# A change to a kernel

A Trainium2 kernel in Tile. Each change is traced through the code before it is run; then its result is given, and at the end why.

## The inputs

From the reference program:

~~~python
D_MODEL = 1024
BATCH = 1
SEQ = 256
DEPTH = 1
MEM_TOKENS = 256
GRID_W = 64
Q_BLOCK = 128
ROPE_THETA = 10000.0
A_HEADS = 8
A_KV_HEADS = 2
A_GROUP = A_HEADS // A_KV_HEADS
A_HEAD_DIM = D_MODEL // 16
D_A = A_HEADS * A_HEAD_DIM
B_HEADS = 4
B_HEAD_DIM = D_MODEL // 16
B_VDIM = 2 * B_HEAD_DIM
D_B = B_HEADS * B_VDIM
D_MIX = D_A + D_B
A_Q_COLS = A_HEADS * A_HEAD_DIM
A_KV_COLS = A_KV_HEADS * A_HEAD_DIM
B_QK_COLS = B_HEADS * 2 * B_HEAD_DIM
B_V_COLS = B_HEADS * B_VDIM
D_IN_PROJ = A_Q_COLS + 2 * A_KV_COLS + 2 * B_QK_COLS + B_V_COLS
IN_SPLITS = (A_Q_COLS,
             A_Q_COLS + A_KV_COLS,
             A_Q_COLS + 2 * A_KV_COLS,
             A_Q_COLS + 2 * A_KV_COLS + B_QK_COLS,
             A_Q_COLS + 2 * A_KV_COLS + 2 * B_QK_COLS)
MEM_HEADS = 4
MEM_HEAD_DIM = D_MODEL // MEM_HEADS
N_EXPERTS = 32
TOP_K = 4
D_FF = D_MODEL
SWIGLU_LIMIT = 7.0
SWIGLU_ALPHA = 1.702
DEEPNORM_ALPHA = (2.0 * DEPTH) ** 0.25
LN_EPS = 1e-5
RMS_EPS = 1e-6
def setup_inputs(seed: int = 0) -> dict:
    key = jax.random.key(seed)
    ks = jax.random.split(key, 32)
    L, D, E, F = DEPTH, D_MODEL, N_EXPERTS, D_FF
    def nrm(k, shape, std):
        return std * jax.random.normal(k, shape, jnp.float32)
    def gain(k, shape):
        return 1.0 + nrm(k, shape, 0.02)
    return {
        'x': nrm(ks[0], (BATCH, SEQ, D), 1.0),
        'mem': nrm(ks[1], (BATCH, MEM_TOKENS, D), 1.0),
        'w_in': nrm(ks[2], (L, D, D_IN_PROJ), D ** -0.5),
        'a_q_norm': gain(ks[3], (L, A_HEAD_DIM)),
        'a_k_norm': gain(ks[4], (L, A_HEAD_DIM)),
        'b_lambda_q1': nrm(ks[5], (L, B_HEAD_DIM), 0.1),
        'b_lambda_k1': nrm(ks[6], (L, B_HEAD_DIM), 0.1),
        'b_lambda_q2': nrm(ks[7], (L, B_HEAD_DIM), 0.1),
        'b_lambda_k2': nrm(ks[8], (L, B_HEAD_DIM), 0.1),
        'b_subln': gain(ks[9], (L, B_VDIM)),
        'w_mix_out': nrm(ks[10], (L, D_MIX, D), D_MIX ** -0.5 * DEEPNORM_BETA),
        'ln1_g': gain(ks[11], (L, D)),
        'ln1_b': nrm(ks[12], (L, D), 0.02),
        'w_mem_q': nrm(ks[13], (L, D, D), D ** -0.5),
        'w_mem_kv': nrm(ks[14], (L, D, 2 * D), D ** -0.5),
        'w_mem_out': nrm(ks[15], (L, D, D), D ** -0.5 * DEEPNORM_BETA),
        'ln2_g': gain(ks[16], (L, D)),
        'ln2_b': nrm(ks[17], (L, D), 0.02),
        'w_router': nrm(ks[18], (L, D, E), D ** -0.5),
        'b_router': nrm(ks[19], (L, E), 0.01),
        'w_e_gate': nrm(ks[20], (L, E, D, F), D ** -0.5),
        'b_e_gate': nrm(ks[21], (L, E, F), 0.02),
        'w_e_up': nrm(ks[22], (L, E, D, F), D ** -0.5),
        'b_e_up': nrm(ks[23], (L, E, F), 0.02),
        'w_e_down': nrm(ks[24], (L, E, F, D), F ** -0.5 * DEEPNORM_BETA),
        'b_e_down': nrm(ks[25], (L, E, D), 0.02),
        'ln3_g': gain(ks[26], (L, D)),
        'ln3_b': nrm(ks[27], (L, D), 0.02),
    }
def setup_inputs(seed=0):
    import zlib
    import numpy as np
    out = dict(_drawn_inputs(seed))
    spreads = {}
    factors = {'a_q_norm': 8.0,
     'a_k_norm': 8.0,
     'b_lambda_q1': 8.0,
     'b_subln': 5.462,
     'b_router': 3.294,
     'b_e_gate': 8.0,
     'b_e_up': 8.0,
     'b_e_down': 6.496,
     'ln3_g': 2.801,
     'ln3_b': 3.118}
    for name, (base, spread) in spreads.items():
        noise = np.random.default_rng([zlib.crc32(name.encode()), seed]).standard_normal(out[name].shape)
        drawn = base * np.exp(spread * noise) if base else spread * noise
        out[name] = jnp.asarray(drawn.astype(out[name].dtype))
    for name, factor in factors.items():
        out[name] = (out[name] * factor).astype(out[name].dtype)
    return out
~~~

## The kernel

This version passes the check below. Parts that the changes do not touch are left out, as marked.

~~~python
import math
from contextlib import ExitStack
import numpy as np
import concourse.bass as bass
import concourse.tile as tile
from concourse import mybir
from concourse.bass import ds
from concourse._compat import with_exitstack
F32 = mybir.dt.float32
F32R = mybir.dt.float32r
BF = mybir.dt.bfloat16
I32 = mybir.dt.int32
U32 = mybir.dt.uint32
AF = mybir.ActivationFunctionType
OP = mybir.AluOpType
# ... lines 16 to 18 left out
D = 1024
# ... lines 20 to 25 left out
LIMIT = 7.0
SWI = 1.702
GRID_W = 64
THETA = 10000.0
NSTATIC = 2
SCAP = 64
CAPS = [192, 128, 96, 96, 96, 96] + [64] * 10 + [32] * 14
# ... lines 33 to 43 stand in the diff
    t = np.arange(NTOK)
    def cs(pos, dim):
        inv = np.float32(THETA) ** (-np.arange(0, dim, 2, dtype=np.float32) / np.float32(dim))
        ang = pos.astype(np.float32)[:, None] * inv.astype(np.float32)[None, :]
        return np.cos(ang).astype(np.float32), np.sin(ang).astype(np.float32)
    cr, sr = cs(t // GRID_W, 32)
    cc, sc = cs(t % GRID_W, 32)
    cb, sb = cs(t, 64)
    tab = np.concatenate([cr, cr, cc, cc, -sr, sr, -sc, sc, cb, cb, -sb, sb], axis=1)
    return np.ascontiguousarray(tab.astype(np.float32))
def jobs_of(cap):
    out, base = [], 0
    while cap - base >= 64:
        out.append((base, 64))
        base += 64
    if cap > base:
        out.append((base, cap - base))
    return out
@with_exitstack
def layer(ctx, tc, a, out):
    nc = tc.nc
# ... lines 65 to 113 stand in the diff
        return [add_load(v[:, 4 * i:4 * i + 4, c0:c0 + 512], 4) for i in range(2)]
    w_in = a["w_in"][0]
    L_aq = half_loads(w_in, 0)
    L_akv = [add_load(w_in.rearrange("(k p) c -> p k c", p=128)[:, :, 512:768], 8)]
    L_bq = half_loads(w_in, 768)
    L_bk = half_loads(w_in, 1280)
    L_bv = half_loads(w_in, 1792)
    w_kv = a["w_mem_kv"][0]
    L_mk = [half_loads(w_kv, 0), half_loads(w_kv, 512)]
    L_mv = [half_loads(w_kv, 1024)]
    L_mix = [half_loads(a["w_mix_out"][0], 0), half_loads(a["w_mix_out"][0], 512)]
    L_mv.append(half_loads(w_kv, 1536))
    L_q = [half_loads(a["w_mem_q"][0], 0), half_loads(a["w_mem_q"][0], 512)]
    L_o = [half_loads(a["w_mem_out"][0], 0), half_loads(a["w_mem_out"][0], 512)]
# ... lines 128 to 131 left out
    def expert_loads(get_e):
        res = []
        for j, v in enumerate((wg_v, wu_v, wd_v)):
            for i in range(4):
                def src(v=v, i=i):
# ... lines 137 to 140 left out
                res.append(add_load(src, 2))
        return res
    L_e = []
    for e in range(NSTATIC):
        L_e.append(expert_loads(lambda e=e: e))
    for r in ORDER:
        box = {}
        def get_e(r=r, box=box):
            if "v" not in box:
                box["v"] = nc.values_load(ids_i[0:1, r:r + 1], engines=[SP], min_val=0, max_val=NE - 1)
            return box["v"]
        L_e.append(expert_loads(get_e))
    ident = cst.tile([128, 128], F32)
# ... lines 154 to 172 stand in the diff
    gk = core.tile([128, 64], F32)
    nc.scalar.dma_start(gq, a["a_q_norm"].to_broadcast([128, 64]))
    nc.scalar.dma_start(gk, a["a_k_norm"].to_broadcast([128, 64]))
    lams = core.tile([128, 4, 64], F32)
    for i, n in enumerate(("b_lambda_q1", "b_lambda_k1", "b_lambda_q2", "b_lambda_k2")):
        nc.scalar.dma_start(lams[:, i, :], a[n].to_broadcast([128, 64]))
    rows = core.tile([40, 128], F32)
    for i, n in enumerate(("ln1_g", "ln1_b", "ln2_g", "ln2_b")):
        nc.scalar.dma_start(rows[8 * i:8 * i + 8, :], a[n].rearrange("o (k p) -> (o k) p", p=128))
    nc.scalar.dma_start(rows[32:33, :], a["b_subln"])
    wr = cst.tile([128, 8, NE], F32)
# ... lines 184 to 196 stand in the diff
    eps_rms = cst.tile([128, 1], F32)
    V.memset(eps_rms, RMS_EPS)
    iota = cst.tile([128, 256], F32)
    G.iota(iota, pattern=[[1, 256]], base=-64, channel_multiplier=0, allow_small_or_imprecise_dtypes=True)
    tri = cst.tile([128, 2, 256], BF)
    G.memset(tri, 1.0)
    for c in range(2):
        G.affine_select(tri[:, c, :], tri[:, c, :], pattern=[[1, 256]], compare_op=OP.is_gt, fill=0.0,
                        base=-128 * c, channel_multiplier=-1)
    for c in range(2):
        G.affine_select(tri[:, c, :], tri[:, c, :], pattern=[[1, 256]], compare_op=OP.not_equal, fill=512.0,
                        base=-128 * c, channel_multiplier=-1)
# ... lines 209 to 211 left out
    for j in range(3):
        G.iota(ecol[32 * j:32 * j + 32, :], pattern=[[0, 1]], base=0, channel_multiplier=1,
# ... lines 214 to 217 left out
    V.scalar_tensor_tensor(keyc0, capc, 64.0, ecol, op0=OP.mult, op1=OP.add)
    sub512 = cst.tile([96, 1], F32)
    V.tensor_scalar(sub512, capc, 512.0, None, op0=OP.add)
    erow = cst.tile([96, NE], F32)
    G.iota(erow, pattern=[[1, NE]], base=0, channel_multiplier=0, allow_small_or_imprecise_dtypes=True)
# ... lines 223 to 230 left out
    while r0 < NE:
        cap = CAPS[r0] if r0 < len(CAPS) else 0
        r1 = r0
        while r1 < NE and (CAPS[r1] if r1 < len(CAPS) else 0) == cap:
# ... lines 235 to 241 left out
    V.tensor_reduce(nlam[:, 0:2], lprod, axis=AX.X, op=OP.add)
    S.activation(nlam[:, 0:2], nlam[:, 0:2], AF.Exp)
# ... lines 244 to 254 left out
    def transposes(dst, src, evac, bk_):
        for k0 in range(0, 8, 2):
            p = bk_()
            pv = p.rearrange("p (k t) -> p k t", k=2)
            for k in range(2):
                for c in range(2):
                    T.transpose(pv[:, k, 128 * c:128 * c + 128], src[:, c, 128 * (k0 + k):128 * (k0 + k) + 128], ident)
            evac(dst, pv, k0)
    def put(dst, sl, pv):
        S.copy(dst[0][:, sl, :], pv)
# ... lines 265 to 285 stand in the diff
        return act.tile([128, 512], F32, name="t512", tag="t512", bufs=T512)
    def rope(ps, ct, st, nh, hd, dst, perm8=False):
        v = ps.rearrange("p (h d) -> p h d", d=64)
        cosb = ct[:, None, :].to_broadcast([128, nh, 64])
        tc_ = t512()
        V.tensor_tensor(tc_[:, 0:nh * 64].rearrange("p (h d) -> p h d", d=64), v, cosb, op=OP.mult)
        ts_ = t512()
        half = hd // 2
        nr = 64 // hd
        if nr == 1:
            x = ps.rearrange("p (h t i) -> p h t i", t=2, i=half)
# ... lines 297 to 300 left out
        else:
            x = ps.rearrange("p (h r t i) -> p h r t i", r=nr, t=2, i=half)
            d = ts_[:, 0:nh * 64].rearrange("p (h r t i) -> p h r t i", r=nr, t=2, i=half)
            sv = st.rearrange("p (r t i) -> p r t i", r=nr, t=2)
            for t in range(2):
                V.tensor_tensor(d[:, :, :, t, :], x[:, :, :, 1 - t, :],
                                sv[:, None, :, t, :].to_broadcast([128, nh, nr, half]), op=OP.mult)
        if perm8:
            f = lambda t: t.rearrange("p (g j d) -> p g j d", g=2, d=64)
# ... lines 310 to 322 stand in the diff
    G.memset(kTB[64:128, :, 0, :], 0.0)
    G.memset(kTB[0:64, :, 1, :], 0.0)
    ssq = act.tile([128, 2, 10], F32)
# ... lines 326 to 344 stand in the diff
        S.activation(sq, pq[c], AF.Square)
        V.tensor_reduce(ssq[:, c, 0:8], sq.rearrange("p (h d) -> p h d", d=64), axis=AX.X, op=OP.add)
        sk = tmp(128, "sk")
        S.activation(sk, pkv[c][:, 0:128], AF.Square)
        V.tensor_reduce(ssq[:, c, 8:10], sk.rearrange("p (h d) -> p h d", d=64), axis=AX.X, op=OP.add)
    qA, kA = [], []
    for c in range(2):
        q = t512()
        rope(pq[c], tabq[:, c, 0:64], tabq[:, c, 64:128], 8, 32, q, True)
        k = tmp(128, "kro")
        rope(pkv[c][:, 0:128], tabk[:, c, 0:64], tabk[:, c, 64:128], 2, 32, k)
        S.copy(vA[:, c, :], pkv[c][:, 128:256])
        qA.append(q)
        kA.append(k)
    S.activation(rst, ssq, AF.Sqrt, bias=eps_rms, scale=1.0 / 64)
# ... lines 360 to 362 left out
    for c in range(2):
        kn = tmp(128, "kn")
        V.tensor_tensor(kn.rearrange("p (h d) -> p h d", d=64), kA[c].rearrange("p (h d) -> p h d", d=64),
                        rst[:, c, 8:10].unsqueeze(2).to_broadcast([128, 2, 64]), op=OP.mult)
        kA[c] = kn
    p = bank()
    for c in range(2):
        T.transpose(p[:, 128 * c:128 * c + 128], kA[c], ident)
    S.copy(kTA[0:64, 0, :], p[0:64, 0:256])
    S.copy(kTA[64:128, 1, :], p[64:128, 0:256])
    for j0 in range(0, 4, 2):
        p = bank()
        pv = p.rearrange("p (j t) -> p j t", j=2)
        for j in range(2):
            for c in range(2):
                T.transpose(pv[:, j, 128 * c:128 * c + 128],
                            qA[c][:, 128 * (j0 + j):128 * (j0 + j) + 128], ident)
        V.tensor_copy(qTA[:, j0:j0 + 2, :], pv)
    def softmax_parts(p, nsc, scale_aps, scale_imm):
        mx = tmp(2, "mx", 4)
        V.tensor_reduce(mx, p.rearrange("p (h s) -> p h s", h=2), axis=AX.X, op=OP.max)
# ... lines 384 to 386 left out
        for i in range(2):
            if scale_aps is not None:
# ... lines 389 to 392 left out
            S.activation(e[:, 256 * i:256 * i + 256], p[:, 256 * i:256 * i + 256], AF.Exp, bias=nb[:, i:i + 1],
                         scale=scale_aps[i] if scale_aps is not None else scale_imm, accum_out=sm[:, i:i + 1])
# ... lines 395 to 397 left out
    def transpose_p(parts):
        p = bank()
        pv = p.rearrange("p (k t) -> p k t", k=2)
        for c in range(2):
            for k in range(2):
                T.transpose(pv[:, k, 128 * c:128 * c + 128], parts[c][:, 128 * k:128 * k + 128], ident)
        pt = act.tile([128, 2, NTOK], F32, name="pt", tag="pt", bufs=PTS)
# ... lines 405 to 411 stand in the diff
        for c in range(2):
            p = bank()
            T.matmul(p, qTA[:, j, 128 * c:128 * c + 128], kTA.rearrange("p h t -> p (h t)"), start=True, stop=True)
            e, rs = softmax_parts(p, nsq[:, c, j:j + 5:4], [scq[:, c, j:j + 1], scq[:, c, j + 4:j + 5]], None)
            for i in range(2):
                V.tensor_scalar(e[:, 256 * i:256 * i + 256], e[:, 256 * i:256 * i + 256], rs[:, i:i + 1], None, op0=OP.mult)
            pr.append(e)
        for i in range(2):
            PT[j + 4 * i] = transpose_p([pr[0][:, 256 * i:256 * i + 256], pr[1][:, 256 * i:256 * i + 256]])
        if j % 2:
            for i in (j // 2, j // 2 + 2):
                p = bank()
# ... lines 424 to 427 left out
                                 PT[2 * i + u][:, k, :], start=(k == 0), stop=(k == 1))
                put(OT, slice(i, i + 1), p[:, 0:256].unsqueeze(1))
    p = bank()
    T.transpose(p[:, 0:33], rows[0:33, :], ident[0:33, 0:33])
    cols = act.tile([128, 33], F32)
    V.tensor_copy(cols, p[:, 0:33])
    g08 = act.tile([128, 1], F32)
# ... lines 435 to 444 stand in the diff
        done(2)
    for j0 in range(0, 4, 2):
        p = bank()
        pv = p.rearrange("p (j t) -> p j t", j=2)
        for j in range(2):
            for c in range(2):
                T.transpose(pv[:, j, 128 * c:128 * c + 128], bq[c][:, 128 * (j0 + j):128 * (j0 + j) + 128], ident)
        V.tensor_copy(qTB[:, j0:j0 + 2, :], pv)
    for j0 in range(0, 4, 2):
        p = bank()
        pv = p.rearrange("p (j t) -> p j t", j=2)
        for j in range(2):
            for c in range(2):
# ... lines 458 to 471 stand in the diff
        for c in range(2):
            p = bank()
            T.matmul(p, qTB[:, hh, 128 * c:128 * c + 128], kTB[:, hh].rearrange("p h t -> p (h t)"), start=True, stop=True)
            e, rs = softmax_parts(p, None, None, 0.125)
            lr = tmp(1, "lr", 4)
            V.tensor_scalar(lr, rs[:, 1:2], lam, None, op0=OP.mult)
            V.tensor_scalar(e[:, 256:512], e[:, 256:512], lr, None, op0=OP.mult)
            V.scalar_tensor_tensor(e[:, 0:256], e[:, 0:256], rs[:, 0:1], e[:, 256:512], op0=OP.mult, op1=OP.subtract)
            pr.append(e)
        PTB.append(transpose_p([pr[0][:, 0:256], pr[1][:, 0:256]]))
    sB = act.tile([128, 2, 4], F32)
    ob = []
    for c in range(2):
        p = bank()
# ... lines 486 to 490 left out
        S.activation(sq, p, AF.Square)
        V.tensor_reduce(sB[:, c, :], sq.rearrange("p (h d) -> p h d", d=128), axis=AX.X, op=OP.add)
        ob.append(p)
    S.activation(sB, sB, AF.Sqrt, bias=eps_rms, scale=1.0 / 128)
    V.reciprocal(sB, sB)
    onat = []
    for c in range(2):
# ... lines 498 to 500 left out
        onat.append(o)
    for j0 in range(0, 4, 2):
        p = bank()
        pv = p.rearrange("p (j t) -> p j t", j=2)
        for j in range(2):
            for c in range(2):
                T.transpose(pv[:, j, 128 * c:128 * c + 128], onat[c][:, 128 * (j0 + j):128 * (j0 + j) + 128], ident)
# ... lines 508 to 532 stand in the diff
            for h in range(2):
                V.scalar_tensor_tensor(r[:, 512 * h:512 * h + 512], base[c][:, 512 * h:512 * h + 512], ALPHA,
                                       ps_of(c, h), op0=OP.mult, op1=OP.add)
                V.bn_stats(st[:, h, :], r[:, 512 * h:512 * h + 512])
            mv = act.tile([128, 2], F32, name="mv", tag="mv", bufs=2)
            V.bn_aggr(mv, st)
            sd = act.tile([128, 1], F32, name="sd", tag="sd", bufs=2)
            S.activation(sd, mv[:, 1:2], AF.Sqrt, bias=eps_ln)
            V.reciprocal(sd, sd)
            V.tensor_scalar(r, r, mv[:, 0:1], sd, op0=OP.subtract, op1=OP.mult)
            zs.append(r)
        return zs
# ... lines 545 to 554 stand in the diff
    def zT(dst, zs, gi):
        for k0 in range(0, 8, 2):
            p = bank()
            pv = p.rearrange("p (k t) -> p k t", k=2)
            for k in range(2):
                for c in range(2):
                    T.transpose(pv[:, k, 128 * c:128 * c + 128], zs[c][:, 128 * (k0 + k):128 * (k0 + k) + 128], ident)
            for k in range(2):
                kk = k0 + k
                gc_, bc_ = cols[:, gi + kk:gi + kk + 1], cols[:, gi + 8 + kk:gi + 9 + kk]
                if isinstance(dst, list):
                    t = act.tile([128, 256], F32, name="zt", tag="zt", bufs=2)
                    V.tensor_scalar(t, pv[:, k, :], gc_, bc_, op0=OP.mult, op1=OP.add)
                    S.copy(dst[0][:, kk, :], t)
                    V.tensor_tensor(dst[1][:, kk, :], t, dst[0].bitcast(F32)[:, kk, :], op=OP.subtract)
                elif k:
# ... lines 571 to 602 stand in the diff
    for x_, n in enumerate(("b_e_gate", "b_e_up")):
        b = b3[x_]
        o = keep.tile([96, D], BF, name=n + "3")
        G.tensor_copy(o, b)
        G.tensor_tensor(b, b, o, op=OP.subtract)
        G.tensor_copy(o[32:64, :], b[32:64, :])
        G.tensor_copy(o[64:96, :], b[64:96, :])
        G.tensor_tensor(b[64:96, :], b[64:96, :], o[64:96, :], op=OP.subtract)
# ... lines 611 to 617 stand in the diff
            p = bank()
            for i in range(2):
                for k in range(2):
                    jb = 2 * (2 * hp + i) + k
                    T.matmul(p[:, 256 * i:256 * i + 256], QTM[:, jb, 128 * c:128 * c + 128], KTM[:, jb, :],
                             start=(k == 0), stop=(k == 1))
# ... lines 624 to 626 left out
            pr.append(e)
        for i in range(2):
            h = 2 * hp + i
            pt = transpose_p([pr[0][:, 256 * i:256 * i + 256], pr[1][:, 256 * i:256 * i + 256]])
            p = bank()
            for b in range(2):
                for k in range(2):
                    T.matmul(p[:, 256 * b:256 * b + 256], VM[:, k, 256 * h + 128 * b:256 * h + 128 * b + 128],
# ... lines 635 to 645 stand in the diff
        e_.tensor_tensor(t, z2[c], lnb[:, 0, :], op=OP.mult)
        e_.tensor_tensor(x2[:, c, :].rearrange("t (k p) -> t p k", k=8), t.rearrange("t (p k) -> t p k", k=8),
                         lnb[:, 1, :].rearrange("t (p k) -> t p k", k=8), op=OP.add)
    lt = bank()
    for k in range(8):
        T.matmul(lt[0:NE, 0:NTOK], wr[:, k, :], X2T[:, k, :], start=(k == 0), stop=(k == 7))
    lts = t512()[0:NE, 0:NTOK]
    S.activation(lts, lt[0:NE, 0:NTOK], AF.Identity, bias=br)
    lg = bank()
    for c in range(2):
        T.transpose(lg[:, NE * c:NE * c + NE], lts[:, 128 * c:128 * c + 128], ident[0:NE, 0:NE])
# ... lines 657 to 667 left out
    G.iota(er128, pattern=[[1, NE]], base=0, channel_multiplier=0, allow_small_or_imprecise_dtypes=True)
# ... lines 669 to 672 left out
    V.tensor_reduce(mask, hit, axis=AX.X, op=OP.add)
# ... lines 674 to 677 left out
    V.tensor_tensor(ex, lgs, mx8[:, :, 0:1].to_broadcast([128, 2, NE]), op=OP.subtract)
    S.activation(ex, ex, AF.Exp)
    V.tensor_tensor(ex, ex, mask, op=OP.mult)
    es = late.tile([128, 2], F32)
    V.tensor_reduce(es, ex, axis=AX.X, op=OP.add)
    V.reciprocal(es, es)
    comb = late.tile([128, 2, NE], F32)
    V.tensor_tensor(comb, ex, es.unsqueeze(2).to_broadcast([128, 2, NE]), op=OP.mult)
    pp = bank()
# ... lines 687 to 689 left out
    V.tensor_scalar(posT, pp[0:NE, 0:NTOK], sub512[0:NE, :], None, op0=OP.subtract)
    pc = bank()
# ... lines 692 to 695 left out
    keyc = keep.tile([96, 1], F32)
    V.tensor_scalar(keyc, pc[0:96, 0:1], keyc0, None, op0=OP.subtract)
    keyr = late.tile([96, NE], F32)
    V.tensor_tensor(keyr, pc[0:96, 8:8 + NE], keyr0, op=OP.subtract)
    gtm = late.tile([96, NE], F32)
    rank = late.tile([96, 1], F32)
    V.tensor_scalar(gtm, keyr, keyc, 0.0, op0=OP.is_gt, op1=OP.add, accum_out=rank)
# ... lines 703 to 705 left out
    pi = bank()
    T.matmul(pi[0:1, 0:NE], ecol[0:NE, :], perm[0:NE, 0:NE], start=True, stop=True)
    V.tensor_copy(ids_i, pi[0:1, 0:NE])
    ct_ = bank()
    for c in range(2):
        T.transpose(ct_[0:NE, 128 * c:128 * c + 128], comb[:, c, :], ident)
    combT = keep.tile([128, NTOK], F32)
    G.memset(combT, 0.0)
    S.copy(combT[0:NE, :], ct_[0:NE, 0:NTOK])
    pos = cst.tile([128, 2, NC_], F32)
    cmb = cst.tile([128, 2, NC_], F32)
    for dst, src, eng in ((pos, posT, V.tensor_copy), (cmb, combT, S.copy)):
        p = bank()
        for c in range(2):
# ... lines 720 to 730 stand in the diff
        nc.scalar.dma_start(bd[0:NE, :], a["b_e_down"][0])
        Y = [[bank() for h in range(2)] for c in range(2)]
        for c in range(2):
            for h in range(2):
                T.matmul(Y[c][h], combT[:, 128 * c:128 * c + 128], bd[:, 512 * h:512 * h + 512], start=True, stop=False,
                         skip_group_check=True)
        fl = keep.tile([128, 2, NE], F32)
# ... lines 738 to 740 left out
        kcnt = keep.tile([NE, 1], F32)
        V.tensor_scalar(kcnt, keyc[0:NE, :], ecol[0:NE, :], 1.0 / 64, op0=OP.add, op1=OP.mult)
        pf = bank()
        T.matmul(pf[0:NE, 0:1], perm[0:NE, 0:NE], kcnt, start=True, stop=True)
        T.matmul(pf[0:NE, 1:2], perm[0:NE, 0:NE], ecol[0:NE, :], start=True, stop=True)
        T.transpose(pf[0:NE, 2:3], caprow[0:1, :], ident[0:1, 0:1])
        fcol = keep.tile([NE, 4], F32)
        V.tensor_copy(fcol[:, 0:3], pf[0:NE, 0:3])
        V.tensor_tensor(fcol[:, 3:4], fcol[:, 0:1], fcol[:, 2:3], op=OP.is_gt)
        tri32 = keep.tile([NE, NE], F32)
        G.memset(tri32, 1.0)
        G.affine_select(tri32, tri32, pattern=[[1, NE]], compare_op=OP.is_gt, fill=0.0, base=0, channel_multiplier=-1)
        T.matmul(pf[0:NE, 8:9], tri32, fcol[:, 3:4], start=True, stop=True)
        fpos = keep.tile([NE, 1], F32)
        V.tensor_copy(fpos, pf[0:NE, 8:9])
        wsel = keep.tile([NE, NE], F32)
        V.tensor_scalar(wsel, erow[0:NE, :], fpos, fcol[:, 3:4], op0=OP.is_equal, op1=OP.mult)
        ones32 = keep.tile([NE, 1], F32)
        V.memset(ones32, 1.0)
        pl = bank()
# ... lines 761 to 768 left out
    seq += [(r, jobs_of(CAPS[r]), L_e[NSTATIC + i], 64) for i, r in enumerate(ORDER)]
    groups, slot_of, at = [], {}, 0
    for x, (col, jobs, Ls, _) in enumerate(seq):
        for base, n in jobs:
            if at % n:
                raise AssertionError("slots")
            if at == 0:
                groups.append([])
            groups[-1].append((x, col, base, n, at))
            slot_of[x, base] = (len(groups) - 1, at)
            at = (at + n) % 128
    assert at == 0
    ready = {}
    def gather(g):
        if g >= len(groups) or g in ready:
            return
        oh = moe.tile([128, 2, 128], F32, name="oh")
        oc = moe.tile([128, 2, 128], F32, name="oc")
        for x, col, base, n, s0 in groups[g]:
            off = base if col >= NE else base + 64
            for c in range(2):
# ... lines 790 to 807 stand in the diff
        sc = moe.tile([128, 2, 128], F32, name="sc")
        S.copy(sc, p[:, 0:256].rearrange("p (c n) -> p c n", c=2))
        oa = moe.tile([128, D], F32, name="oa")
        ready[g] = (xgT, sc, oa)
    def scatter(g, last, Y):
        xgT, sc, oa = ready[g]
# ... lines 814 to 816 left out
    def gu(p, col, n, s0, xgT, b3_, ws):
        nb = 128 // n
        w = D // nb
# ... lines 820 to 822 left out
        for k in range(8):
            for t in range(nb):
                T.matmul(p[n * t:n * t + n, 0:w], xgT[:, k, s0:s0 + n], ws[k // 2][:, k % 2, w * t:w * t + w],
# ... lines 826 to 829 left out
    for x, (col, jobs, Ls, _) in enumerate(seq):
        wgs = [get(i) for i in Ls[0:4]]
        ts = []
        for base, n in jobs:
            g, s0 = slot_of[x, base]
            gather(g)
            p = pbank()
            pv = gu(p, col, n, s0, ready[g][0], bg3, wgs)
            w = pv.shape[1]
            gc = moe.tile([128, 512], F32, name="gc", bufs=3)
            V.tensor_scalar(gc[:, 0:w], pv, LIMIT, None, op0=OP.min)
            sg = moe.tile([128, 512], F32, name="sg")
            S.activation(sg[:, 0:w], gc[:, 0:w], AF.Sigmoid, scale=SWI)
            G.tensor_tensor(gc[:, 0:w], gc[:, 0:w], sg[:, 0:w], op=OP.mult)
            ts.append(gc)
# ... lines 845 to 850 left out
        wus = [get(i) for i in Ls[4:8]]
        hs = []
        for (base, n), gc in zip(jobs, ts):
            g, s0 = slot_of[x, base]
            p = pbank()
            pv = gu(p, col, n, s0, ready[g][0], bu3, wus)
            w = pv.shape[1]
            uc = moe.tile([128, 512], F32, name="uc")
            V.tensor_scalar(uc[:, 0:w], pv, LIMIT, -LIMIT, op0=OP.min, op1=OP.max)
            V.scalar_tensor_tensor(uc[:, 0:w], uc[:, 0:w], 1.0, gc[:, 0:w], op0=OP.add, op1=OP.mult)
            p = pbank()
            for j in range(w // 128):
                T.transpose(p[:, 128 * j:128 * j + 128], uc[:, 128 * j:128 * j + 128], ident)
            hT = moe.tile([128, 4, 128], F32, name="hT", bufs=3)
            S.copy(hT[:, 0:w // 128, :], p[:, 0:w].rearrange("p (j s) -> p j s", j=w // 128))
            hs.append(hT)
        done(4)
        wds = [get(i) for i in Ls[8:12]]
        for (base, n), hT in zip(jobs, hs):
            g, s0 = slot_of[x, base]
            oa = ready[g][2]
            nb = 128 // n
            w = D // nb
            p = pbank()
            for kk in range(8):
                b, j = divmod(kk, 8 // nb)
                for t in range(nb):
                    T.matmul(p[n * t:n * t + n, 0:w], hT[:, j, n * b:n * b + n], wds[kk // 2][:, kk % 2, w * t:w * t + w],
                             start=(kk == 0), stop=(kk == 7), skip_group_check=True)
            for t in range(nb):
                if t % 2:
                    V.tensor_copy(oa[s0:s0 + n, w * t:w * t + w], p[n * t:n * t + n, 0:w])
                else:
                    S.copy(oa[s0:s0 + n, w * t:w * t + w], p[n * t:n * t + n, 0:w])
            filled[g] += n
            if filled[g] == 128:
# ... lines 887 to 893 stand in the diff
        for h in range(2):
            V.scalar_tensor_tensor(
                res[c][:, 512 * h:512 * h + 512].rearrange("t (p k) -> t p k", k=8),
                x2[:, c, :].rearrange("t (k p) -> t p k", k=8)[:, 64 * h:64 * h + 64, :], ALPHA,
                Y[c][h].rearrange("t (p k) -> t p k", k=8), op0=OP.mult, op1=OP.add)
    nov = nc.values_load(flist[0:1, 0:1], min_val=0, max_val=NE)
    fslots = [rtile() for i in range(8)]
    with tc.For_i(0, nov) as i:
# ... lines 902 to 904 left out
        nc.sync.dma_start(fb[0:1, 0, :], a["b_e_gate"][0][ds(ev, 1), :])
        nc.sync.dma_start(fb[0:1, 1, :], a["b_e_up"][0][ds(ev, 1), :])
        on = moe.tile([1, 128], F32, name="on", bufs=1)
        V.memset(on, 1.0)
        cf = moe.tile([128, 2], F32, name="cf", bufs=1)
# ... lines 910 to 914 left out
        for c in range(2):
            for h in range(2):
                p = bank()
                for k in range(4):
                    T.transpose(p[:, 128 * k:128 * k + 128], x2[:, c, 512 * h + 128 * k:512 * h + 128 * k + 128], ident)
                V.tensor_copy(xT[:, c, 4 * h:4 * h + 4, :], p.rearrange("p (k s) -> p k s", k=4))
        def dense(v, lhs, bias, evac):
            ws = []
            for j in range(4):
                wv = fslots[4 + j].rearrange("p (k c) -> p k c", k=2)
                nc.sync.dma_start(wv, v[ds(ev, 1), :, 2 * j:2 * j + 2, :].rearrange("o p k c -> p (o k) c"))
                ws.append(wv)
            for c in range(2):
                for h in range(2):
                    p = pbank()
                    if bias is not None:
                        T.matmul(p, on, fb[0:1, bias, 512 * h:512 * h + 512], start=True, stop=False)
                    for k in range(8):
                        T.matmul(p, lhs[:, c, k, :], ws[k // 2][:, k % 2, 512 * h:512 * h + 512],
                                 start=(k == 0 and bias is None), stop=(k == 7))
                    evac(p, c, h)
        def ev_gate(p, c, h):
            gc = gcf[:, c, h, :]
            V.tensor_scalar(gc, p, LIMIT, None, op0=OP.min)
            sg = moe.tile([128, 512], F32, name="sg")
            S.activation(sg, gc, AF.Sigmoid, scale=SWI)
            V.tensor_tensor(gc, gc, sg, op=OP.mult)
        def ev_up(p, c, h):
            uc = moe.tile([128, 512], F32, name="uc")
            V.tensor_scalar(uc, p, LIMIT, -LIMIT, op0=OP.min, op1=OP.max)
            V.scalar_tensor_tensor(uc, uc, 1.0, gcf[:, c, h, :], op0=OP.add, op1=OP.mult)
            p2 = bank()
            for j in range(4):
                T.transpose(p2[:, 128 * j:128 * j + 128], uc[:, 128 * j:128 * j + 128], ident)
            S.copy(hTf[:, c, 4 * h:4 * h + 4, :], p2.rearrange("p (j s) -> p j s", j=4))
        def ev_down(p, c, h):
            V.scalar_tensor_tensor(res[c][:, 512 * h:512 * h + 512], p, cf[:, c:c + 1], res[c][:, 512 * h:512 * h + 512],
# ... lines 952 to 956 left out
    nc.scalar.dma_start(gb3[:, 0, :], a["ln3_g"].to_broadcast([128, D]))
    nc.scalar.dma_start(gb3[:, 1, :], a["ln3_b"].to_broadcast([128, D]))
    for c in range(2):
        r = res[c]
        st = moe.tile([128, 2, 6], F32, name="st3")
        for h in range(2):
            V.bn_stats(st[:, h, :], r[:, 512 * h:512 * h + 512])
        mv = moe.tile([128, 2], F32, name="mv3")
        V.bn_aggr(mv, st)
        sd = moe.tile([128, 1], F32, name="sd3")
        S.activation(sd, mv[:, 1:2], AF.Sqrt, bias=eps_ln)
        V.reciprocal(sd, sd)
        V.tensor_scalar(r, r, mv[:, 0:1], sd, op0=OP.subtract, op1=OP.mult)
        for h in range(2):
            s = slice(512 * h, 512 * h + 512)
# ... lines 972 to 974 left out
_INS = ['x', 'mem', 'w_in', 'a_q_norm', 'a_k_norm', 'b_lambda_q1', 'b_lambda_k1', 'b_lambda_q2',
        'b_lambda_k2', 'b_subln', 'w_mix_out', 'ln1_g', 'ln1_b', 'w_mem_q', 'w_mem_kv', 'w_mem_out',
        'ln2_g', 'ln2_b', 'w_router', 'b_router', 'w_e_gate', 'b_e_gate', 'w_e_up', 'b_e_up',
        'w_e_down', 'b_e_down', 'ln3_g', 'ln3_b']
def kernel(**inputs):
# ... lines 980 to 983 left out
    for name in _INS:
        v = np.ascontiguousarray(inputs[name])
        arrays[f"in_{name}"] = v
        args[name] = nc.dram_tensor(f"in_{name}", v.shape, mybir.dt.from_np(v.dtype), kind="ExternalInput").ap()
    v = rope_tables()
    arrays["in_tab"] = v
    args["tab"] = nc.dram_tensor("in_tab", v.shape, F32, kind="ExternalInput").ap()
    out = nc.dram_tensor("out_0", (1, NTOK, D), F32, kind="ExternalOutput").ap()
# ... lines 992 to 995 left out
~~~

## The check

Each version is built for the chip and then run in the instruction-level simulator with its race detector on. The run must end, and the outputs must be finite and agree with the reference within bounds. A version can fail by a data race, a semaphore race, a deadlock, NaN or inf, wrong values, a read of memory that it has not written, or a refusal by the build. The simulator fills memory that was never written with NaN and refuses most reads of bytes that still belong to an earlier tile. Tile gives a tile its slot at its first write; tiles of one tag take their slots in the order in which the code first writes them, while other ready work may be reordered; a deadlock over slots is found when the kernel is built. The race detector takes semaphore waits and drains, with what follows from them, as order. Queue order serves between TensorE's matmuls and transposes, except in the row-tile case below; on another engine it does not order a compute instruction's write after an earlier compute instruction's read, whatever the distance. It also counts as data races, when nothing orders them, two engines on one PSUM bank and 32-partition quadrant, reads included; two matmuls from different row tiles of one tiling mode into one bank and quadrant; and two Pool instructions in which different Q7 cores both read or both write the same 16 partitions, the cores being counted from each operand's start partition. A wait on an engine's compute instruction covers its earlier compute instructions. Most reads of SBUF or PSUM bytes last written under another tensor's name are refused, padding included.

## Change 1, to the kernel above

~~~diff
--- before.py
+++ after.py
@@ -33,11 +33,9 @@
 ORDER = [16, 17, 18, 19, 0, 20, 21, 1, 22, 23, 2, 24, 3, 25, 4, 26, 5, 27] + list(range(6, 16)) + [28, 29]
 assert sorted(ORDER) == list(range(NE - NSTATIC))
 NC_ = NE + NSTATIC
-RING = 7
-RING2 = 10
+SLOTS = 19
+RAW = 7
 PA = 3
-BIGS = 8
-HIS = 4
 T512 = 8
 PTS = 5
 def rope_tables():
@@ -65,49 +63,59 @@
     V, S, G, T = nc.vector, nc.scalar, nc.gpsimd, nc.tensor
     cst = ctx.enter_context(tc.tile_pool(name="cst", bufs=1))
     base = (nc.sbuf_base + 31) // 32 * 32
-    ctx.enter_context(nc.sbuf_tensor("arena", [128, 2048 * RING], F32))
-    slots = [nc.alloc_sbuf_tensor_at(f"w{i}", [128, 2048], F32, offset=base + 8192 * i).ap() for i in range(RING)]
-    slots_lo = [nc.alloc_sbuf_tensor_at(f"wlo{i}", [128, 2048], F32R, offset=base + 8192 * i).ap() for i in range(RING)]
+    ctx.enter_context(nc.sbuf_tensor("arena", [128, 2048 * SLOTS], F32))
+    def at(name, cols, dt, off):
+        return nc.alloc_sbuf_tensor_at(name, [128, cols], dt, offset=base + off).ap()
+    SW = [at(f"sw{i}", 2048, F32, 8192 * i) for i in range(SLOTS)]
+    SR = [at(f"sr{i}", 2048, F32R, 8192 * i) for i in range(SLOTS)]
+    SWH = [[at(f"swh{i}_{h}", 1024, F32, 8192 * i + 4096 * h) for h in range(2)] for i in range(SLOTS)]
+    SRH = [[at(f"srh{i}_{h}", 1024, F32R, 8192 * i + 4096 * h) for h in range(2)] for i in range(SLOTS)]
+    free = list(range(SLOTS))
+    def take():
+        return free.pop(0)
+    def give(*ss):
+        free.extend(ss)
     psum = ctx.enter_context(tc.tile_pool(name="psum", bufs=8 - PA, space=PSUM))
     psumA = ctx.enter_context(tc.tile_pool(name="psuma", bufs=PA, space=PSUM))
     def bank():
         return psum.tile([128, 512], F32, name="ps", tag="ps")
     def pbank():
         return psumA.tile([128, 512], F32, name="pa", tag="pa")
-    loads, state = [], {"emitted": 0, "used": 0}
-    free = list(range(RING))
+    loads, state = [], {"emitted": 0, "used": 0, "raw": RAW}
     def add_load(src, shape):
-        loads.append([src, shape, None])
+        loads.append([src, shape, None, None])
         return len(loads) - 1
     def pump():
-        while state["emitted"] < len(loads):
-            if not free:
-                return
+        while state["emitted"] < len(loads) and free and state["emitted"] - state["used"] < state["raw"]:
             ld = loads[state["emitted"]]
-            ld.append(free.pop(0))
-            w = slots[ld[3]]
+            ld[2] = take()
             src = ld[0]() if callable(ld[0]) else ld[0]
-            wv = w.rearrange("p (k c) -> p k c", k=ld[1])
-            nc.sync.dma_start(wv, src)
-            ld[2] = wv
+            nc.sync.dma_start(SW[ld[2]].rearrange("p (k c) -> p k c", k=ld[1]), src)
             state["emitted"] += 1
     def get(i):
         pump()
-        assert loads[i][2] is not None, i
-        return loads[i][2]
+        ld = loads[i]
+        assert ld[2] is not None, (i, free, state)
+        return SW[ld[2]].rearrange("p (k c) -> p k c", k=ld[1])
     def gets(i):
-        wv = get(i)
-        kn = wv.shape[1]
-        hi = hip.tile([128, 2048], F32R, name="hi", tag="hi").rearrange("p (k c) -> p k c", k=kn)
-        lo = slots_lo[loads[i][3]].rearrange("p (k c) -> p k c", k=kn)
+        pump()
+        kn, raw = loads[i][1], loads[i][2]
+        hi = take()
+        loads[i][3] = hi
+        res = []
         for h in range(2):
-            k = slice(h * kn // 2, (h + 1) * kn // 2)
-            S.copy(hi[:, k], wv[:, k])
-            V.tensor_tensor(lo[:, k], wv[:, k], hi.bitcast(F32)[:, k], op=OP.subtract)
-        return hi, lo
+            S.copy(SRH[hi][h], SWH[raw][h])
+            V.tensor_tensor(SRH[raw][h], SWH[raw][h], SRH[hi][h].bitcast(F32), op=OP.subtract)
+            for k in range(kn // 2):
+                c = 2048 // kn
+                res.append([SRH[hi][h][:, c * k:c * k + c], SRH[raw][h][:, c * k:c * k + c]])
+        return res
     def done(n=1):
         for i in range(n):
-            free.append(loads[state["used"]][3])
+            ld = loads[state["used"]]
+            give(ld[2])
+            if ld[3] is not None:
+                give(ld[3])
             state["used"] += 1
     def half_loads(w, c0):
         v = w.rearrange("(k p) c -> p k c", p=128)
@@ -154,19 +162,16 @@
     G.memset(ident, 1.0)
     G.affine_select(ident, ident, pattern=[[1, 128]], compare_op=OP.is_equal, fill=0.0, base=0, channel_multiplier=-1)
     att = ExitStack()
-    bigp = att.enter_context(tc.tile_pool(name="bigp", bufs=BIGS))
-    hip = att.enter_context(tc.tile_pool(name="hip", bufs=HIS))
     act = att.enter_context(tc.tile_pool(name="act", bufs=1))
     core_stack = ExitStack()
     core = core_stack.enter_context(tc.tile_pool(name="core", bufs=1))
-    def big():
-        return bigp.tile([128, 2048], F32, name="big", tag="big")
-    def load_x():
-        X = big().rearrange("p (c d) -> p c d", c=2)
+    def load_x(sx):
+        X = SW[sx].rearrange("p (c d) -> p c d", c=2)
         for c in range(2):
             nc.sync.dma_start(X[:, c, :], a["x"][0][128 * c:128 * c + 128, :])
         return X
-    X = load_x()
+    s_x = take()
+    X = load_x(s_x)
     tab = core.tile([128, 2, 256], F32)
     nc.scalar.dma_start(tab, a["tab"].rearrange("(c p) d -> p c d", p=128))
     gq = core.tile([128, 64], F32)
@@ -184,13 +189,14 @@
     nc.scalar.dma_start(wr, a["w_router"][0].rearrange("(k p) e -> p k e", p=128))
     br = cst.tile([NE, 1], F32)
     nc.scalar.dma_start(br, a["b_router"].rearrange("o e -> e o"))
-    def ln_rows(g, b):
-        t = big().rearrange("p (c d) -> p c d", c=2)
+    def ln_rows(sl, g, b):
+        t = SW[sl].rearrange("p (c d) -> p c d", c=2)
         nc.scalar.dma_start(t[:, 0, :], a[g].to_broadcast([128, D]))
         nc.scalar.dma_start(t[:, 1, :], a[b].to_broadcast([128, D]))
         return t
+    s_mem = take()
     pump()
-    MEM = big().rearrange("p (c d) -> p c d", c=2)
+    MEM = SW[s_mem].rearrange("p (c d) -> p c d", c=2)
     nc.scalar.dma_start(MEM, a["mem"][0].rearrange("(c p) d -> p c d", p=128))
     eps_ln = cst.tile([128, 1], F32)
     V.memset(eps_ln, LN_EPS)
@@ -265,21 +271,23 @@
         V.tensor_tensor(dst[1][:, sl, :], pv, dst[0].bitcast(F32)[:, sl, :], op=OP.subtract)
     def ev_split(dst, pv, k0):
         put(dst, slice(k0, k0 + 2), pv)
-    def pair():
-        return [bigp.tile([128, 2048], F32R, name="big", tag="big").rearrange("p (k t) -> p k t", k=8)
-                for i in range(2)]
-    XT = pair()
+    def pair(ss):
+        return [SR[i].rearrange("p (k t) -> p k t", k=8) for i in ss]
+    s_xt = [take(), take()]
+    XT = pair(s_xt)
     transposes(XT, X, ev_split, bank)
+    give(s_x)
     def mm3(ps, ah, al, bh, bl, first, last):
         T.matmul(ps, ah, bh, start=first, stop=False)
         T.matmul(ps, al, bh, start=False, stop=False)
         T.matmul(ps, ah, bl, start=False, stop=last)
-    def proj(ps, lhs, wts, n):
-        kk = 0
-        for wh, wl in wts:
-            for k in range(wh.shape[1]):
-                mm3(ps, lhs(0, kk), lhs(1, kk), wh[:, k, 0:n], wl[:, k, 0:n], kk == 0, kk == 7)
-                kk += 1
+    def proj(pss, lhs, wts, n):
+        for kk, (wh, wl) in enumerate(wts):
+            for c, ps in pss:
+                mm3(ps, lhs[0][:, kk, 128 * c:128 * c + 128], lhs[1][:, kk, 128 * c:128 * c + 128],
+                    wh[:, 0:n], wl[:, 0:n], kk == 0, kk == 7)
+    def weights(Ls):
+        return [w for i in Ls for w in gets(i)]
     def tmp(n, nm="tmp", bufs=2):
         return act.tile([128, n], F32, name=nm, tag=nm, bufs=bufs)
     def t512():
@@ -310,13 +318,12 @@
             G.tensor_tensor(dst.rearrange("p (j g d) -> p g j d", g=2, d=64), f(tc_), f(ts_), op=OP.add)
         else:
             G.tensor_tensor(dst, tc_[:, 0:nh * 64], ts_[:, 0:nh * 64], op=OP.add)
-    def xt(c):
-        return lambda i, k: XT[i][:, k, 128 * c:128 * c + 128]
-    qT = big().rearrange("p (g j t) -> p g j t", g=2, j=4)
+    s_qt, s_ktb = take(), take()
+    qT = SW[s_qt].rearrange("p (g j t) -> p g j t", g=2, j=4)
     qTA, qTB = qT[:, 0], qT[:, 1]
     kTA = core.tile([128, 2, NTOK], F32)
     vA = core.tile([128, 2, 128], F32)
-    kTB = big().rearrange("p (j h t) -> p j h t", j=4, h=2)
+    kTB = SW[s_ktb].rearrange("p (j h t) -> p j h t", j=4, h=2)
     vB = core.tile([128, 2, 512], F32)
     G.memset(kTA[64:128, 0, :], 0.0)
     G.memset(kTA[0:64, 1, :], 0.0)
@@ -326,19 +333,11 @@
     rst = act.tile([128, 2, 10], F32)
     scq = act.tile([128, 2, 8], F32)
     nsq = act.tile([128, 2, 8], F32)
-    ws = [gets(i) for i in L_aq]
-    pq = []
-    for c in range(2):
-        p = pbank()
-        proj(p, xt(c), ws, 512)
-        pq.append(p)
+    pq = [pbank() for c in range(2)]
+    proj(list(enumerate(pq)), XT, weights(L_aq), 512)
     done(2)
-    ws = [gets(i) for i in L_akv]
-    pkv = []
-    for c in range(2):
-        p = pbank()
-        proj(p[:, 0:256], xt(c), ws, 256)
-        pkv.append(p)
+    pkv = [pbank()[:, 0:256] for c in range(2)]
+    proj(list(enumerate(pkv)), XT, weights(L_akv), 256)
     done(1)
     for c in range(2):
         sq = t512()
@@ -405,7 +404,8 @@
         V.tensor_copy(pt[:, 0, :], pv[:, 0, :])
         S.copy(pt[:, 1, :], pv[:, 1, :])
         return pt
-    OT = pair()
+    s_ot = [take(), take()]
+    OT = pair(s_ot)
     PT = {}
     for j in range(4):
         pr = []
@@ -435,10 +435,10 @@
     V.tensor_scalar(g08, cols[:, 32:33], 1.0 - LAMBDA_INIT, None, op0=OP.mult)
     bq, bk = [], []
     for L, lst in ((L_bq, bq), (L_bk, bk)):
-        ws = [gets(i) for i in L]
+        ws = weights(L)
         for c in range(2):
             p = pbank()
-            proj(p, xt(c), ws, 512)
+            proj([(c, p)], XT, ws, 512)
             q = t512()
             rope(p, tab[:, c, 128:192], tab[:, c, 192:256], 8, 64, q)
             lst.append(q)
@@ -458,14 +458,17 @@
                 T.transpose(pv[:, j, 128 * c:128 * c + 128], bk[c][:, 128 * (j0 + j):128 * (j0 + j) + 128], ident)
         S.copy(kTB[0:64, j0:j0 + 2, 0, :], pv[0:64])
         V.tensor_copy(kTB[64:128, j0:j0 + 2, 1, :], pv[64:128])
-    ws = [gets(i) for i in L_bv]
+    ws = weights(L_bv)
     for c in range(2):
         p = pbank()
-        proj(p, xt(c), ws, 512)
+        proj([(c, p)], XT, ws, 512)
         S.copy(vB[:, c, :], p)
     done(2)
-    MT = pair()
+    give(*s_xt)
+    s_mt = [take(), take()]
+    MT = pair(s_mt)
     transposes(MT, MEM, ev_split, pbank)
+    give(s_mem)
     PTB = []
     for hh in range(4):
         pr = []
@@ -508,25 +511,27 @@
         sl = slice(4 + j0, 6 + j0)
         S.activation(OT[0][:, sl, :], pv, AF.Copy, scale=g08)
         V.scalar_tensor_tensor(OT[1][:, sl, :], pv, g08, OT[0].bitcast(F32)[:, sl, :], op0=OP.mult, op1=OP.subtract)
+    give(s_qt, s_ktb)
     core_stack.close()
     keep = ctx.enter_context(tc.tile_pool(name="keep", bufs=1, side="right"))
     late = att.enter_context(tc.tile_pool(name="late", bufs=1))
     def projT(dst, src, Ls, jb0, eng):
-        ws = [gets(i) for i in Ls]
+        ws = weights(Ls)
         for j0 in range(0, 4, 2):
             p = pbank()
             for j in range(2):
                 for k in range(8):
-                    wh, wl = [w[:, k % 4, 128 * (j0 + j):128 * (j0 + j) + 128] for w in ws[k // 4]]
+                    wh, wl = [w[:, 128 * (j0 + j):128 * (j0 + j) + 128] for w in ws[k]]
                     mm3(p[:, 256 * j:256 * j + 256], wh, wl, src[0][:, k, :], src[1][:, k, :], k == 0, k == 7)
             eng(dst[:, jb0 + j0:jb0 + j0 + 2, :], p.rearrange("p (j t) -> p j t", j=2))
         done(2)
-    KTM = big().rearrange("p (k t) -> p k t", k=8)
+    s_ktm = take()
+    KTM = SW[s_ktm].rearrange("p (k t) -> p k t", k=8)
     for h in range(2):
         projT(KTM, MT, L_mk[h], 4 * h, S.copy)
-    def resid_ln(base, ps_of, tag):
+    def resid_ln(sl, base, ps_of):
         zs = []
-        rr = big().rearrange("p (c d) -> p c d", c=2)
+        rr = SW[sl].rearrange("p (c d) -> p c d", c=2)
         for c in range(2):
             r = rr[:, c, :]
             st = act.tile([128, 2, 6], F32, name="st", tag="st", bufs=2)
@@ -545,10 +550,10 @@
     def out_proj(Ls, srcT):
         ps = {}
         for h in range(2):
-            ws = [gets(i) for i in Ls[h]]
+            ws = weights(Ls[h])
             for c in range(2):
                 p = pbank()
-                proj(p, lambda i, k: srcT[i][:, k, 128 * c:128 * c + 128], ws, 512)
+                proj([(c, p)], srcT, ws, 512)
                 ps[c, h] = p
             done(2)
         return ps
@@ -571,32 +576,43 @@
                     S.activation(dst[:, kk, :], pv[:, k, :], AF.Identity, bias=bc_, scale=gc_)
                 else:
                     V.tensor_scalar(dst[:, kk, :], pv[:, k, :], gc_, bc_, op0=OP.mult, op1=OP.add)
-    VM = big().rearrange("p (c d) -> p c d", c=2)
+    s_vm = take()
+    VM = SW[s_vm].rearrange("p (c d) -> p c d", c=2)
     def proj_v(h):
-        ws = [gets(i) for i in L_mv[h]]
+        ws = weights(L_mv[h])
         for c in range(2):
             p = pbank()
-            proj(p, lambda i, k: MT[i][:, k, 128 * c:128 * c + 128], ws, 512)
+            proj([(c, p)], MT, ws, 512)
             S.copy(VM[:, c, 512 * h:512 * h + 512], p)
         done(2)
     proj_v(0)
     ps = out_proj(L_mix, OT)
-    X = load_x()
-    z1 = resid_ln([X[:, 0, :], X[:, 1, :]], lambda c, h: ps[c, h], "m")
-    X1T = pair()
+    give(*s_ot)
+    s_x, s_x1 = take(), take()
+    X = load_x(s_x)
+    z1 = resid_ln(s_x1, [X[:, 0, :], X[:, 1, :]], lambda c, h: ps[c, h])
+    give(s_x)
+    s_x1t = [take(), take()]
+    X1T = pair(s_x1t)
     zT(X1T, z1, 0)
-    lnb = ln_rows("ln1_g", "ln1_b")
+    s_ln = take()
+    lnb = ln_rows(s_ln, "ln1_g", "ln1_b")
     X1 = z1
     for c in range(2):
         G.tensor_tensor(X1[c], z1[c], lnb[:, 0, :], op=OP.mult)
         G.tensor_tensor(X1[c], X1[c], lnb[:, 1, :], op=OP.add)
+    give(s_ln)
     proj_v(1)
-    QTM = big().rearrange("p (k t) -> p k t", k=8)
+    give(*s_mt)
+    s_qtm = take()
+    QTM = SW[s_qtm].rearrange("p (k t) -> p k t", k=8)
     for h in range(2):
         projT(QTM, X1T, L_q[h], 4 * h, S.copy)
+    give(*s_x1t)
     b3 = []
-    for n in ("b_e_gate", "b_e_up"):
-        b = big()[0:96, 0:D]
+    s_b3 = take()
+    for x_, n in enumerate(("b_e_gate", "b_e_up")):
+        b = SW[s_b3][0:96, D * x_:D * x_ + D]
         for j in range(3):
             nc.scalar.dma_start(b[32 * j:32 * j + 32, :], a[n][0])
         b3.append(b)
@@ -611,7 +627,9 @@
         G.tensor_copy(o[64:96, :], b[64:96, :])
         b3[x_] = o
     bg3, bu3 = b3
-    OT2 = pair()
+    give(s_b3)
+    s_ot2 = [take(), take()]
+    OT2 = pair(s_ot2)
     for hp in range(2):
         pr = []
         for c in range(2):
@@ -635,11 +653,14 @@
                              pt[:, k, :], start=(k == 0), stop=(k == 1))
             put(OT2, slice(2 * h, 2 * h + 2), p.rearrange("p (b t) -> p b t", b=2))
     ps2 = out_proj(L_o, OT2)
-    z2 = resid_ln(X1, lambda c, h: ps2[c, h], "x")
-    X2T = big().rearrange("p (k t) -> p k t", k=8)
+    give(*s_ot2, s_ktm, s_vm, s_qtm)
+    s_z2, s_x2t, s_ln = take(), take(), take()
+    z2 = resid_ln(s_z2, X1, lambda c, h: ps2[c, h])
+    X2T = SW[s_x2t].rearrange("p (k t) -> p k t", k=8)
     zT(X2T, z2, 16)
-    x2 = keep.tile([128, 2, D], F32)
-    lnb = ln_rows("ln2_g", "ln2_b")
+    s_x2 = take()
+    x2 = SW[s_x2].rearrange("p (c d) -> p c d", c=2)
+    lnb = ln_rows(s_ln, "ln2_g", "ln2_b")
     for c in range(2):
         t = z2[c]
         e_ = V if c == 0 else G
@@ -720,11 +741,9 @@
             T.matmul(p[:, NC_ * c:NC_ * c + NC_], src[0:NE, 128 * c:128 * c + 128], perm[0:NE, :], start=True, stop=True)
         eng(dst, p[:, 0:2 * NC_].rearrange("p (c e) -> p c e", c=2))
     att.close()
-    ring2 = ctx.enter_context(tc.tile_pool(name="ring2", bufs=1, reuse_waits="tile"))
     moe = ctx.enter_context(tc.tile_pool(name="moe", bufs=2, reuse_waits="tile"))
-    for i in range(RING2):
-        free.append(len(slots))
-        slots.append(ring2.tile([128, 2048], F32, name=f"v{i}"))
+    give(s_x1, s_z2, s_x2t, s_ln)
+    state["raw"] = SLOTS
     def finish_routing():
         bd = moe.tile([128, D], F32, name="oa")
         G.memset(bd, 0.0)
@@ -790,18 +809,15 @@
                 G.tensor_scalar(oh[:, c, s0:s0 + n], iota[:, off:off + n], pos[:, c, col:col + 1], None, op0=OP.is_equal)
                 V.tensor_scalar(oc[:, c, s0:s0 + n], iota[:, off:off + n], pos[:, c, col:col + 1], cmb[:, c, col:col + 1],
                                 op0=OP.is_equal, op1=OP.mult)
-        xg = moe.tile([128, D], F32, name="xg", bufs=1)
-        for h in range(2):
-            p = bank()
-            for c in range(2):
-                T.matmul(p, oh[:, c, :], x2[:, c, 512 * h:512 * h + 512], start=(c == 0), stop=(c == 1))
-            S.copy(xg[:, 512 * h:512 * h + 512], p)
         xgT = moe.tile([128, 8, 128], F32, name="xgT")
         for h in range(2):
             p = bank()
             for k in range(4):
-                T.transpose(p[:, 128 * k:128 * k + 128], xg[:, 512 * h + 128 * k:512 * h + 128 * k + 128], ident)
-            V.tensor_copy(xgT[:, 4 * h:4 * h + 4, :], p.rearrange("p (k s) -> p k s", k=4))
+                for c in range(2):
+                    T.matmul(p[:, 128 * k:128 * k + 128], x2[:, c, 512 * h + 128 * k:512 * h + 128 * k + 128], oh[:, c, :],
+                             start=(c == 0), stop=(c == 1))
+            eng = V.tensor_copy if h else S.copy
+            eng(xgT[:, 4 * h:4 * h + 4, :], p.rearrange("p (k s) -> p k s", k=4))
         p = bank()
         for c in range(2):
             T.transpose(p[:, 128 * c:128 * c + 128], oc[:, c, :], ident)
@@ -887,7 +903,7 @@
                 scatter(g, g == len(groups) - 1, Y)
         done(4)
     def rtile():
-        return slots[free.pop(0)]
+        return SW[take()]
     rt = rtile().rearrange("p (c d) -> p c d", c=2)
     res = [rt[:, c, :] for c in range(2)]
     for c in range(2):
~~~

### Trace

**1. Hunks.**
- Constants: `SLOTS = 19` and `RAW = 7` replace the four pool sizes.
- Arena: 19 × 8192 B, with names `sw{i}`, `sr{i}` (whole slot) and `swh{i}_{h}`, `srh{i}_{h}` (4096 B halves). `pump`, `gets` and `done` are rewritten over `take`/`give`.
- `bigp` and `hip` are removed; `X` moves to `SW[s_x]`.
- `ln_rows` and `MEM` move to arena slots.
- `pair` moves to `SR`; `proj` puts `kk` outside `c`; `weights` is new.
- `qT` and `kTB` move to slots.
- `pq` and `pkv`: two `pa` banks each, filled interleaved.
- `OT`, B projections, `MT`, `projT`, `KTM`, `resid_ln`, `out_proj`: slots and flat weight lists.
- `VM`, `X1T`, `QTM`, `b3` (one slot, two halves), `OT2`, `X2T`, `x2`: slots.
- `ring2` is removed; `state["raw"] = SLOTS`.
- `gather`: `xg` is removed, `xgT` comes from matmuls.
- `rtile` uses `take()`.

**2. Does `take()` ever pop an empty list?** Free count, starting at 19:
- `s_x`, `s_mem`: 17. The first `pump` emits 7 loads: 10. `s_xt`: 8, `give(s_x)`: 9. `s_qt`, `s_ktb`: 7.
- `L_aq`: `pump` adds none (7 outstanding), two `hi`: 5, `done(2)`: 9. `L_akv`: pump 2, one `hi`: 6, `done(1)`: 8. `s_ot`: 6.
- `L_bq`: pump 1, two `hi`: 3, done: 7. `L_bk` and `L_bv`: 5, 3, 7 each.
- `give(*s_xt)` 9, `s_mt` 7, `s_mem` 8, `s_qt`/`s_ktb` 10, `s_ktm` 9. Each `L_mk`: 7, 5, 9. `s_vm` 8; `proj_v(0)` and both `L_mix` halves: 6, 4, 8.
- `s_ot` 10, `s_x`/`s_x1` 8, 9, `s_x1t` 7, `s_ln` 6, 7. `proj_v(1)`: 5, 3, 7. `s_mt` 9, `s_qtm` 8, each `L_q`: 6, 4, 8. `s_x1t` 10, `s_b3` 9, 10, `s_ot2` 8, each `L_o`: 6, 4, 8.
- Five given: 13; four taken: 9; four given: 13. With 5 raw loads outstanding and `s_x2`, that is 19, which matches `SLOTS`.

After the last expert 18 are free, and `rtile` takes 1 + 8 and one more for `gb3`. The minimum in the attention phase is 3. In the expert phase `pump` stops on an empty `free`, and `get` needs only four loads at a time. The list never underflows.

**3. Is `ids_i` read early?** The furthest `pump` before routing reaches five loads past `L_o`. The two static experts own 24 loads, so `values_load(ids_i…)` is not traced until the expert loop, after `V.tensor_copy(ids_i, …)`.

**4. Space.** The attention phase had 7 + 8 + 4 = 19 slots and has 19 now, and `x2` leaves `keep`. The expert phase had 17 slots + `x2` 8 KiB + `xg` 4 KiB = 148 KiB and now has 152 KiB. The printed large `moe` tags add, in bytes: `oh` 2048, `oc` 2048, `xgT` 8192, `sc` 2048, `oa` 8192, `gc` 6144, `sg` 4096, `uc` 4096, `hT` 6144, `on` 512, together 43520. With the arena's 155648 that is 199168. The printed large `cst` tiles (`ident` 512, `wr` 1024, `iota` 1024, `tri` 1024, `pos` and `cmb` 544) and `keep` tiles (two bf16 rows 4096, `combT` 1024, `fl` 256, `tri32` and `wsel` 256) add 9760, giving 208928. The Trainium skill, SBUF — State Buffer, puts the usable size near 208 KiB, 212992 B. About 4 KB remains for small tiles. The allocations of `fb`, `xT`, `gcf`, `hTf`, `posT` and `perm` are left out, so the total cannot be formed. A refusal is possible and is not shown.

**5. Who writes `swh{i}_{h}` before `gets` reads it?** Slots are popped in order: `s_x` = 0, `s_mem` = 1, loads 0..6 = slots 2..8, `s_xt` = 9, 10, `s_qt` = 11, `s_ktb` = 12. Load 0 is `nc.sync.dma_start(SW[ld[2]].rearrange(...), src)`, which writes bytes 16384..24575 of the arena under `sw2`. The first `gets(0)` has `raw = 2`, `hi = 13`, and issues `S.copy(SRH[hi][h], SWH[raw][h])`. For `h = 0` it reads `swh2_0`, bytes 16384..20479.

Every use of `SWH` in the diff is one of the two input operands in `gets`; no line writes it. The bytes were last written under `sw2`. The old code read `wv`, the very view of `slots[...]` that the DMA wrote, and read `lo` under the name that wrote it. The check refuses most reads of bytes last written under another tensor's name. Waiting on the DMA does not alter the name, so this read is refused on every schedule.

**6. What runs before that read?** `transposes(XT, X, …)` reads `sw0`, which `load_x` wrote. `put` writes `sr9` and `sr10`, and reads `dst[0].bitcast(F32)`, a view of `sr9` that `S.copy` has just written. Both are read under their writing names. The copy in step 5 depends only on load 0, so it comes early in the run.

**7. Weight indexing.** For `kn = 4`: `c = 512`, half `h` holds `k = 2h, 2h+1`, four entries per load, eight for two loads. For `kn = 8`: `c = 256`, four per half, eight in all. `kk` runs 0..7 and `kk == 7` stops the group. `ws[k]` in `projT` picks the row block that `ws[k // 4]` with `k % 4` picked. Matmuls read `srh` names that `gets` wrote. The indices hold.

**8. Deadlock on `pa`?** `PA = 3`: `pq[0]`, `pq[1]`, `pkv[0]` take the three slots. `pkv[1]`'s first write, now at `kk = 0`, needs one of the three released, for instance `pq[0]`. Its readers are `S.activation(sq, pq[c], AF.Square)` and `rope(pq[c], …)`. The `t512` first writes up to there are two `sq`, `tc_` and `ts_`, four of 8 buffers, and none needs `pkv`. The `sk` reads of `pkv[0]` are not ready and other work may pass them. No cycle forms.

**9. Slot reuse.** `give(s_x)` returns slot 0 while TensorE transposes may still read `sw0`; it is later rewritten as `sw0` by a load or as `srh0_h`. Ordering across aliased names is the builder's behaviour. A race over a reused slot needs a reuse of a slot, and the first reuse comes after `gets(0)`.

**10. `gather`.** `T.matmul(p[:, 128k…], x2[:, c, …], oh[:, c, :])` gives out[d, s] = Σ_t x2[t, d]·oh[t, s], the transpose that was formed before. Four groups share one bank in sequence. By the Trainium skill, PSUM — Partial Sum Buffer, a start clears written-bits and leaves data; group `k` finishes both `c` before `k+1` starts, and matmuls complete in program order. Each bank has one reader engine. `x2` is written and read as `sw{s_x2}`, and `s_x2` is never given back.

**11. `b3`.** Columns 0..1023 and 1024..2047 of one slot, partitions 0..95, are written by DMA and read under the same name. The two halves do not overlap.

**12. Weighing.** The slot count closes, and no slot cycle appears. A space refusal would come first but is only possible, with the deciding lines left out. An alias race over a reused slot is possible and later. The read of `swh2_0` over bytes written as `sw2` is certain once the kernel runs. The forecast is a refused read at the first `S.copy` in `gets`.

Verdict before the run: it reads memory that it has not written, or goes out of bounds (chance of passing: 4 in 100).

### Result

The version read memory that it had not written, or went out of bounds.

~~~text
RuntimeError: Attempt to read data for sbuf tensor swh2_0_100 (id: 49) accessed memory that's potentially conflicting with
  - sw2_60 (line 68, id: 9)
~~~

## Why change 1 failed

Another version passed the same check. Against the failing version:

~~~diff
--- before.py
+++ after.py
@@ -82,15 +82,20 @@
     def pbank():
         return psumA.tile([128, 512], F32, name="pa", tag="pa")
     loads, state = [], {"emitted": 0, "used": 0, "raw": RAW}
-    def add_load(src, shape):
-        loads.append([src, shape, None, None])
+    def add_load(src, shape, halves=False):
+        loads.append([src, shape, None, None, halves])
         return len(loads) - 1
     def pump():
         while state["emitted"] < len(loads) and free and state["emitted"] - state["used"] < state["raw"]:
             ld = loads[state["emitted"]]
             ld[2] = take()
             src = ld[0]() if callable(ld[0]) else ld[0]
-            nc.sync.dma_start(SW[ld[2]].rearrange("p (k c) -> p k c", k=ld[1]), src)
+            if ld[4]:
+                n = ld[1] // 2
+                for h in range(2):
+                    nc.sync.dma_start(SWH[ld[2]][h].rearrange("p (k c) -> p k c", k=n), src[:, n * h:n * h + n, :])
+            else:
+                nc.sync.dma_start(SW[ld[2]].rearrange("p (k c) -> p k c", k=ld[1]), src)
             state["emitted"] += 1
     def get(i):
         pump()
@@ -119,10 +124,10 @@
             state["used"] += 1
     def half_loads(w, c0):
         v = w.rearrange("(k p) c -> p k c", p=128)
-        return [add_load(v[:, 4 * i:4 * i + 4, c0:c0 + 512], 4) for i in range(2)]
+        return [add_load(v[:, 4 * i:4 * i + 4, c0:c0 + 512], 4, True) for i in range(2)]
     w_in = a["w_in"][0]
     L_aq = half_loads(w_in, 0)
-    L_akv = [add_load(w_in.rearrange("(k p) c -> p k c", p=128)[:, :, 512:768], 8)]
+    L_akv = [add_load(w_in.rearrange("(k p) c -> p k c", p=128)[:, :, 512:768], 8, True)]
     L_bq = half_loads(w_in, 768)
     L_bk = half_loads(w_in, 1280)
     L_bv = half_loads(w_in, 1792)
~~~

`pump` fills a weight slot with `nc.sync.dma_start(SW[ld[2]].rearrange(...), src)`, under the whole-slot name, while `gets` reads it through `SWH[raw][h]`, a second name over the same bytes that no line writes. `s_x` takes slot 0 and `s_mem` slot 1, so load 0 lands in slot 2: bytes 16384..24575 of the arena are written as `sw2`, and `gets` reads 16384..20479 as `swh2_0`. The message names that pair. The reader is likely `S.copy(SRH[hi][h], SWH[raw][h])`, since the subtract needs its output.

The deciding rule is the check's own: most reads of SBUF or PSUM bytes last written under another tensor's name are refused, this copy's among them. The kernel before the change read `wv`, the view its DMA wrote.

The repair marks `half_loads` and `L_akv` as `halves`, the loads that go through `gets`, and `pump` then issues two DMAs into `SWH[ld[2]][h]` from `src[:, n * h:n * h + n, :]`, `n` being 2 or 4. Writer and reader share a name, which cures the fault. Expert loads still use `SW` on both sides.

On a chip the addresses are right. Harm depends on whether Tile made the copy wait for a DMA under an overlapping name; the chip is not run.

The trace in hindsight. The forecast was right. Step 5 decided it, naming `swh2_0` against `sw2`. The sums of step 4 recount: 4128 + 5632 = 9760, and 199168 + 9760 = 208928. Step 9 names the wrong next use of slot 0: in the order of the free list `s_ot` takes slots 18 and 0, so slot 0 is next written as `sr0`, by `put` into `OT[1]`, not as `sw0` or `srh0_h`; the forecast did not rest on it. Step 4's space total rested on left-out allocations and step 9 on unknown builder behaviour. The run was built, which settles space and the `pa` cycle of step 8. The passing version keeps the slot reuse of step 9 unchanged, so the simulator accepts it; the chip is not run.

To carry over. When a change lays several named tensors over the same SBUF bytes, check for each name that is read that a DMA or an engine last wrote those bytes under that same name.
